# A change to a kernel

A Trainium2 kernel in raw Bass. Each change is traced through the code before it is run; then its result is given, and at the end why.

## The inputs

From the reference program:

~~~python
D_MODEL = 1024
BATCH = 1
SEQ = 1024
DEPTH = 1
CHUNK = 64
Q_BLOCK = 128
EPS = 1e-6
MIX_WIDTH = D_MODEL
SB_HEAD_DIM = 64
SB_HEADS = (MIX_WIDTH // 2) // SB_HEAD_DIM
SB_WIDTH = SB_HEADS * SB_HEAD_DIM
MLA_V = 64
MLA_HEADS = (MIX_WIDTH - SB_WIDTH) // MLA_V
MLA_WIDTH = MLA_HEADS * MLA_V
MLA_NOPE = 64
MLA_ROPE = 32
MLA_Q_RANK = 384
MLA_KV_RANK = 256
ROPE_THETA = 10000.0
IN_SPLITS = (SB_WIDTH, SB_WIDTH, SB_WIDTH, MLA_Q_RANK, MLA_KV_RANK, MLA_ROPE)
IN_WIDTH = sum(IN_SPLITS)
MEM_TOKENS = 256
MEM_HEADS = 4
MEM_HEAD_DIM = D_MODEL // MEM_HEADS
N_GROUPS = 4
EXPERTS_PER_GROUP = 4
N_EXPERTS = N_GROUPS * EXPERTS_PER_GROUP
EXPERT_TOP_K = 2
EXPERT_FF = 512
kernel_name = "hybrid_stickbreak_mla_mem_hmoe_layer"
~~~

The reference program's inputs, by name, type and shape:

~~~text
x: float32 [1, 1024, 1024]
mem: float32 [1, 256, 1024]
positions: int32 [1, 1024]
norm_mix_g: float32 [1024]
w_in: float32 [1024, 2208]
mla_q_norm_g: float32 [384]
w_uq: float32 [384, 768]
mla_kv_norm_g: float32 [256]
w_ukv: float32 [256, 1024]
mla_qn_g: float32 [64]
mla_qr_g: float32 [32]
mla_kn_g: float32 [64]
mla_kr_g: float32 [32]
sb_out_g: float32 [512]
mla_out_g: float32 [512]
w_o: float32 [1024, 1024]
norm_mem_g: float32 [1024]
mem_src_g: float32 [1024]
w_mq: float32 [1024, 1024]
w_mkv: float32 [1024, 2048]
mem_qhead_g: float32 [256]
mem_khead_g: float32 [256]
w_mo: float32 [1024, 1024]
norm_moe_g: float32 [1024]
w_group: float32 [1024, 4]
b_group: float32 [4]
w_router: float32 [1024, 16]
b_router: float32 [16]
w_gate: float32 [16, 1024, 512]
w_up: float32 [16, 1024, 512]
w_down: float32 [16, 512, 1024]
~~~

## The kernel

This version passes the check below. Parts that the changes do not touch are left out, as marked.

~~~python
import math
import numpy as np
import concourse.bass as bass
from concourse import mybir
from contextlib import ExitStack
F32 = mybir.dt.float32
F32R = mybir.dt.float32r
BF16 = mybir.dt.bfloat16
I32 = mybir.dt.int32
ACT = mybir.ActivationFunctionType
ALU = mybir.AluOpType
AX = mybir.AxisListType
P = 128
SEQ, DM, MEM = 1024, 1024, 256
T, DC, MT = SEQ // P, DM // P, MEM // P
EPS = 1e-6
HEADS, HD = 8, 64
PAIRS = HEADS // 2
# ... lines 19 to 22 left out
SBW = HEADS * HD
# ... lines 24 to 26 left out
MH, MHD = 4, 256
NG, EG = 4, 4
NE, FF = NG * EG, 512
FC = FF // P
GRP = 4
# ... lines 32 to 35 left out
TAB = SLOTS + 2
PARTS = 4
BIG = 64.0
class Steps:
    def __init__(self, eng, own):
        self.eng, self.own, self.counts, self.last = eng, own, {}, None
    def __call__(self, ins, sem=None):
        sem = self.own if sem is None else sem
        self.counts[sem.name] = self.counts.get(sem.name, 0) + 1
        ins.then_inc(sem, 1)
        self.last = (sem, self.counts[sem.name])
    def settle(self):
        self.eng.wait_ge(*self.last)
def blocks(kind, u):
    return GRP * (UNITS[kind][u][1] + 1)
GROUPS = (("w_v", 2 * SBW, SBW), ("w_q", 0, SBW), ("w_k", SBW, SBW), ("w_cq", MLA0, QR), ("w_ckv", MLA0 + QR, KVR + ROPE),
# ... lines 52 to 58 left out
ORDER = [*range(T)]
FIRST = {"sb": 1, "mla": 0}
def row(kind, n):
    u, k = divmod(n, ROWS)
    first = 1 if kind == "sb" or u < PAIRS else 0
    return u, (k // 2 + first) % GRP, k % 2
ROW_STEPS = {("sb", 8): {-1: (0, 1), 0: (2,), 2: (3,), 3: (4,), 4: (5,), 5: (6,), 6: (7,)},
# ... lines 66 to 68 left out
             ("mla", "last short"): {j: (2 * j, 2 * j + 1) for j in range(4)}}
SCORE_STEPS = {("sb", 8): {0: (2, 3), 3: (4, 5), 5: (6, 7)},
# ... lines 71 to 73 left out
               ("mla", "last short"): {j: (2 * j + 2, 2 * j + 3) for j in range(3)}}
def plan(table, kind, u):
    return table[kind, "last short" if kind == "mla" and u == PAIRS - 1 else blocks(kind, u)]
# ... lines 77 to 82 left out
def transposition_rounds():
    rounds = []
    def add(kind, key, engine, n=2):
        for half in range(n):
            rounds.append(((kind, key, half), engine))
# ... lines 88 to 113 left out
    for j in range(T):
        if j == T - 1:
            add("hT", 0, "dve")
        add("stats", j, "dve", 1)
    for j in range(T - 1):
        add("mqT", j, "act")
        add("hT", j + 1, "dve")
        if j >= 1:
# ... lines 122 to 129 stand in the diff
        add("router", j, "dve", 1)
    add("rank", 0, "dve", 1)
    return rounds
def moe_layer(nc, x, mem, positions, norm_mix_g, w_in, mla_q_norm_g, w_uq, mla_kv_norm_g, w_ukv,
              mla_qn_g, mla_qr_g, mla_kn_g, mla_kr_g, sb_out_g, mla_out_g, w_o, norm_mem_g,
              mem_src_g, w_mq, w_mkv, mem_qhead_g, mem_khead_g, w_mo, norm_moe_g, w_group, b_group,
              w_router, b_router, w_gate, w_up, w_down, out, debug=None):
    ROUNDS = transposition_rounds()
    ROUND = {key: i for i, (key, _) in enumerate(ROUNDS)}
    LAST = {(kind, u): ROUND[kind, u, blocks(kind, u) - 1, 1] for kind in ("sb", "mla") for u in range(N_UNITS)}
    EMPTIED = []
    seen = {"act": 0, "dve": 0}
    for _, engine in ROUNDS:
        seen[engine] += 1
        EMPTIED.append((engine, seen[engine]))
# ... lines 145 to 150 left out
    with ctx:
        def sem(name):
            return ctx.enter_context(nc.semaphore(name))
        def small(name, shape, dt=F32):
            return ctx.enter_context(nc.sbuf_tensor(name, shape, dt))
        ARENA = 50720
        arena = small("arena", [P, ARENA])
        base = nc.sbuf_base - 4 * ARENA
        def over(name, dt, at, *dims):
            assert at + math.prod(dims) <= ARENA
            return nc.alloc_sbuf_tensor_at(name, [P, *dims], dt, offset=base + 4 * at)
        psum = ctx.enter_context(nc.psum_tensor("psum", [P, 8, 512], F32))
        def cut(at, *dims):
            n = math.prod(dims)
            assert at + n <= ARENA
            v = arena[:, at:at + n]
# ... lines 167 to 179 left out
        for g, (name, _, n) in enumerate(GROUPS):
            at = 24576 if g % 2 else 16384
            w_raw.append(cut(at, DC, n))
            w_split.append((over(name + "_high", F32R, at + DC * n, DC, n), over(name + "_rest", F32R, at, DC, n)))
# ... lines 184 to 200 left out
        def row_buffers(kind, first, second):
            bufs = {}
            for b, at in ((0, first), (1, second)):
                for r in range(GRP):
                    n = P * (GRP + r + 1)
                    if b == 0 or not last_row(kind, r):
                        for a in range(2):
                            bufs[r, a, b] = cut(at, n)
                            at += n
# ... lines 210 to 224 left out
        p_short, at = {}, 44288
        for b in range(2):
            for r in range(GRP):
                for a in range(2):
                    if b == 0 and r in (0, 3):
                        p_short[r, a, b] = cut(39424 + (P * GRP if r == 0 else 0) * 2 + P * (r + 1) * a, P * (r + 1))
                    else:
                        p_short[r, a, b] = cut(at, P * (r + 1))
                        at += P * (r + 1)
# ... lines 234 to 239 left out
        wmq_split = (over("w_mq_high", F32R, 32768, DC, DM), over("w_mq_rest", F32R, 24576, DC, DM))
        mvo_raw = over("mvo_raw", F32, 0, DC, DM)
        mvo_split = (over("mvo_high", F32R, 16384, DC, DM), over("mvo_rest", F32R, 0, DC, DM))
# ... lines 243 to 246 left out
        h1T = (over("h1T_high", F32R, 40960, DC, P), over("h1T_rest", F32R, 41984, DC, P))
        h1T_first = (h1T[0], over("h1T_rest_of_tile_0", F32R, 43008, DC, P))
        mq_sb = cut(43008, DM)
        mqT = cut(44032, DC, P)
        mp = cut(45056, MH, MEM)
        mpT = (over("mem_probs_high", F32R, 45056, DC, P), over("mem_probs_rest", F32R, 46080, DC, P))
        tn = mq_sb
        tT = mqT
# ... lines 255 to 266 left out
        mp_last = cut(40960, MH, MEM)
        eq, og, sel, sel2, o1, o2, o12 = (cut(40960 + T * EG * i, T, EG) for i in range(7))
        by_group = cut(41184, T * EG, NG)
# ... lines 270 to 280 left out
        ident = small("ident", [P, P])
        before = small("before", [P, P])
# ... lines 283 to 285 left out
        rtmp = small("rtmp", [P, 5, P])
        mix_sum = rtmp[:, 0:2, :]
        lane = rtmp[:, 2, :]
        slot_no = rtmp[:, 3, 0:TAB]
# ... lines 290 to 301 left out
        kr_all = rtmp[:, 3:5, :].rearrange("p a (b c) -> p (a b) c", c=ROPE)
# ... lines 303 to 317 left out
        m4 = small("m4", [P, MH])
        v4 = small("v4", [P, MH])
        sc = small("sc", [P, MH])
        mmx = small("mmx", [P, MH])
        mnb = small("mnb", [P, MH])
        mrs = small("mrs", [P, MH])
        mri = small("mri", [P, MH])
# ... lines 325 to 331 stand in the diff
        extra = cut(48768, NE)
        ends_0 = cut(48784, NE + 1)
        ends = ends_0[:, 1:NE + 1]
        s4 = cut(48896, 3, T, EG)
        tie4 = small("tie4", [P, EG])
        slotf = small("slotf", [P, SLOTS])
# ... lines 338 to 371 left out
        s_t = sem("transposition_bank_full")
        s_te = {"act": sem("transposition_bank_emptied_by_act"), "dve": sem("transposition_bank_emptied_by_dve")}
# ... lines 374 to 377 left out
        s_wmo = [sem(f"w_mo_loaded{h}") for h in range(MH)]
# ... lines 379 to 407 left out
        s_wql = sem("w_mq_rest_ready")
        s_mvo = [sem(f"mvo_reloaded{i}") for i in range(4)]
        s_mvh = sem("mvo_high_ready")
        s_mvl = sem("mvo_rest_ready")
# ... lines 412 to 417 left out
        s_om = sem("mix_product")
        s_h1 = sem("half_of_mix_added")
        s_h1q = sem("h1_mean_square")
        s_hth1 = sem("h1T_high_ready")
        s_mph = sem("mem_probs_high_ready")
        s_msc = sem("mem_scores_full")
# ... lines 424 to 429 stand in the diff
        s_mop = sem("mem_output_product")
        s_h2 = sem("h2_ready")
        s_h2q = sem("h2_mean_square")
        s_tn = sem("moe_input_ready")
        s_tnd = sem("moe_input_stored")
        s_wr = sem("router_loaded")
# ... lines 436 to 473 left out
        s_act = sem("act_own")
# ... lines 475 to 478 left out
        def bank(i):
            return psum[:, i, :]
# ... lines 481 to 487 left out
        def pair(i):
            return psum[:, 2 * i:2 * i + 2, :].rearrange("p a b -> p (a b)")
        def out_pair(n):
            return pair((2, 1, 3)[n % 3])
        def mix_of(a, j):
            return mix_split[a][:, j % 2, :, :] if j else mix_first[a][:, :, :]
        def scores_of(kind, n):
            if kind == "mla" and n < ROWS * PAIRS:
                return bank(2 + n % 4)
            return pair(1 + n % 2)
        @block.sync
        def _(sp):
            def rows(t):
                return slice(t * P, (t + 1) * P)
            def load_tile(n):
                if n >= XIN:
                    sp.wait_ge(s_t, ROUND[("x", n - XIN, 1)] + 1)
# ... lines 505 to 518 left out
            first = chunks(w_in, GROUPS[0][1], GROUPS[0][1] + SBW)
            for i in range(4):
                sp.dma_start(w_raw[0][:, 2 * i:2 * i + 2, :], first[:, 2 * i:2 * i + 2, :]).then_inc(s_w0[i], 16)
# ... lines 522 to 526 left out
            with nc.allow_non_contiguous_dma(reason="small gain vectors laid along the partitions"):
# ... lines 528 to 541 left out
                sp.dma_start(wr[:, :, 0:NG], w_group.rearrange("(c p) e -> p c e", p=P)).then_inc(s_wr, 16)
                sp.dma_start(wr[:, :, NG:NG + NE], w_router.rearrange("(c p) e -> p c e", p=P)).then_inc(s_wr, 16)
                sp.dma_start(br[:, 0:NG], b_group.partition_broadcast(P)).then_inc(s_wr, 16)
                sp.dma_start(br[:, NG:NG + NE], b_router.partition_broadcast(P)).then_inc(s_wr, 16)
# ... lines 546 to 564 left out
            sp.wait_ge(s_te["act"], EMPTIED[ROUND[("mk", 1, 1)]][1])
# ... lines 566 to 595 left out
            for i in range(4):
                sp.dma_start(mvo_raw[:, 2 * i:2 * i + 2, :],
                             mvo_dram[:, 2 * DM * i:2 * DM * (i + 1)].rearrange("p (a b) -> p a b", a=2)).then_inc(s_mvo[i], 16)
            for j in range(T):
                if j == T - 2:
                    sp.wait_ge(s_mq, T)
# ... lines 602 to 620 left out
            last = sp.snap(n_slots - 1)
# ... lines 622 to 632 left out
        def _(pool):
# ... lines 634 to 667 left out
            whole = rtmp[:, 4, :].bitcast(I32)
# ... lines 669 to 708 left out
        def _(act):
# ... lines 710 to 713 left out
            def empty(key, dst, src):
                i = ROUND[key]
                act.wait_ge(s_t, i + 1)
                do(act.activation(dst, src, ACT.Copy), s_te["act"])
# ... lines 718 to 730 left out
            def input_high(key, dst):
                for half in range(2):
                    i = ROUND[(*key, half)]
                    act.wait_ge(s_t, i + 1)
# ... lines 735 to 761 left out
            def down_turned(kind, i):
                j = ROUND[(kind, i, 0)]
                act.wait_ge(s_t, j + 1)
                first, n = (0, 3) if kind == "cq" else (3, 2)
# ... lines 766 to 853 left out
            def mem_key_turned(m):
                for half in range(2):
                    j = ROUND[("mk", m, half)]
                    act.wait_ge(s_t, j + 1)
# ... lines 858 to 883 left out
            def attention(kind, bufs, s_done, one):
# ... lines 885 to 894 left out
                for u in range(N_UNITS):
# ... lines 896 to 902 left out
                    for j in range(-1, blocks(kind, u)):
# ... lines 904 to 910 left out
                        if kind == "mla" and u >= PAIRS and j in (2, 5):
# ... lines 912 to 914 left out
                            do(act.activation(wo_split[0][:, c, :], wo_raw[:, c, :], ACT.Copy, scale=gmix[:, c:c + 1]), s_woh)
# ... lines 916 to 918 left out
            def up_turned(kind, i):
                for half in range(2):
                    j = ROUND[(kind, i, half)]
                    act.wait_ge(s_t, j + 1)
                    do(act.activation((mkT_h if kind == "kf" else mqT_h)[0:QK, 4 * half:4 * half + 4, i * P:(i + 1) * P],
                                      bank(j % 2)[0:QK, :].rearrange("p (a b) -> p a b", a=4), ACT.Copy,
                                      scale=gk96[0:QK, 0:1] if kind == "kf" else 1.0), s_te["act"])
            for i in range(T):
                if i < T:
# ... lines 928 to 932 left out
                    if i >= 3:
                        act.wait_ge(s_t, ROUND[("kf", i - 3, 1)] + 1)
                    for half in range(2):
                        hs = slice(4 * half, 4 * half + 4)
                        kv = bank(6 + half).rearrange("p (a b) -> p a b", a=4)
                        do(act.activation(sq_k[:, i % 2, hs, :], kv[:, :, 0:NOPE], ACT.Square, scale=rkv))
                        do(act.activation(kf[:, hs, 0:NOPE], kv[:, :, 0:NOPE], ACT.Copy, scale=rkv))
                        do(act.activation(v_mla[:, i, 4 * half * HD:(4 * half + 4) * HD].rearrange("p (a b) -> p a b", a=4),
                                          kv[:, :, NOPE:NOPE + HD], ACT.Copy, scale=rkv), s_q3 if half else None)
                if i >= 2:
                    up_turned("kf", i - 2)
                if i < T:
                    act.wait_ge(s_p3, 2 * i + 2)
                    if i >= 3:
                        act.wait_ge(s_t, ROUND[("qf", i - 3, 1)] + 1)
                    for half in range(2):
                        hs = slice(4 * half, 4 * half + 4)
                        src = bank(4 + half)[:, 0:4 * QK].rearrange("p (a b) -> p a b", a=4)
                        do(act.activation(sq_q[:, i % 2, hs, :], src, ACT.Square, scale=rq))
                        do(act.activation(qf[:, hs, :], src, ACT.Copy, scale=rq), s_q3 if half else None)
                if i >= 2:
                    up_turned("qf", i - 2)
            def exps(n):
# ... lines 956 to 959 left out
                if before_ >= 0:
                    act.wait_ge(s_t, LAST["mla", before_] + 1)
# ... lines 962 to 965 left out
            def tile_of(j):
                return slice(ORDER[j] * P, (ORDER[j] + 1) * P)
            def mix_high_and_square(j):
                do(act.activation(mix_of(0, j), mixT[:, :, tile_of(j)], ACT.Copy), s_mxh)
# ... lines 970 to 973 left out
            def wide(key2, dst, sem_=None):
                for half in range(2):
                    i = ROUND[(*key2, half)]
                    act.wait_ge(s_t, i + 1)
                    do(act.activation(dst[:, 4 * half:4 * half + 4, :].rearrange("p a b -> p (a b)"), bank(i % 2), ACT.Copy),
                       sem_ if sem_ is not None else s_te["act"])
            def mean_square_of(j, to, sem_):
                do(act.activation(junk_b[:, 0:DM].rearrange("p (a b) -> p a b", a=DC), mixT[:, :, tile_of(j)],
                                  ACT.Square, scale=DM ** -0.5, accum_out=to), sem_)
                do.settle()
            def high(s, part, used, steps=range(PARTS)):
# ... lines 985 to 988 left out
                for c in steps:
                    k = slice(n * c, n * c + n)
                    act.activation(split[part][0][:, k, :], stage[part][:, k, :], ACT.Copy).then_inc(s_hi[part], 1)
            act.wait_ge(s_t, LAST["mla", N_UNITS - 1] + 1)
            act.wait_ge(s_pos, 32)
            for j in range(T):
# ... lines 995 to 1001 left out
                if j >= 2:
                    act.wait_ge(s_h1, 2 * (j - 1))
                    mean_square_of(j - 2, mst[:, j - 2:j - 1], s_h1q)
                act.wait_ge(s_wmq[j], 16)
                do(act.activation(wmq_split[0][:, j, :], wmq_raw[:, j, :], ACT.Copy, scale=ghq[:, j:j + 1]), s_wqh)
            wide(("hT", 0), h1T[0], s_hth1)
# ... lines 1008 to 1026 stand in the diff
                    do(act.activation(dst[:, h, :], pair(2)[:, MEM * h:MEM * (h + 1)], ACT.Exp, scale=sc[:, h:h + 1],
                                      bias=mnb[:, h:h + 1], accum_out=mrs[:, h:h + 1]), s_me)
            for j in range(T - 1):
                if j >= 2:
                    act.wait_ge(s_t, ROUND[("router", j - 2, 0)] + 1)
                wide(("mqT", j), mqT)
                wide(("hT", j + 1), h1T[0], s_hth1)
# ... lines 1034 to 1044 stand in the diff
            act.wait_ge(s_mop, T - 1)
            wide(("pT", T - 1), mpT[0], s_mph)
            act.wait_ge(s_h2, T - 1)
            mean_square_of(T - 2, m2[:, 0:1], s_h2q)
            wide(("tT", T - 2), tT)
            high(0, 0, None)
            def last_squares(half):
# ... lines 1052 to 1057 left out
            act.wait_ge(s_t, ROUND[("router", T - 2, 0)] + 1)
            last_squares(1)
            wide(("tT", T - 1), tT)
            act.wait_ge(s_rt, 1)
            act.wait_ge(s_hg, 2)
            do(act.activation(tn, tn, ACT.Copy, scale=rt2[:, 0:1]), s_tn)
# ... lines 1064 to 1066 left out
            def rows_high(s):
                for half in range(2):
                    act.wait_ge(s_xt, 2 * s + 1 + half)
                    act.activation(xT[0][:, 4 * half:4 * half + 4, :].rearrange("p a b -> p (a b)"), bank(half),
                                   ACT.Copy).then_inc(s_xh, 1)
# ... lines 1072 to 1078 left out
            with act.Fori(0, n_slots) as s:
# ... lines 1080 to 1082 left out
                for half in range(2):
                    act.wait_ge(s_ht, 2 * s + 1 + half)
                    act.activation(hTe[0][:, 2 * half:2 * half + 2, :].rearrange("p a b -> p (a b)"),
                                   bank(5 - 2 * half)[:, 0:2 * P], ACT.Copy).then_inc(s_hth, 1)
# ... lines 1087 to 1092 left out
                for half in range(2):
                    act.activation(ysb[:, 512 * half:512 * half + 512], bank(6 + half), ACT.Copy).then_inc(s_yo, 1)
                high(s + 1, 1, None, (1, 2, 3))
        @block.vector
        def _(dve):
            do = Steps(dve, s_dve)
            def one(ins, sem_=None):
                do(ins, sem_)
                do.settle()
            def rsqrt(y, v, sem_=None):
# ... lines 1103 to 1117 left out
                one(dve.tensor_tensor(y, y, w, ALU.mult), sem_)
            def rotate(v, cos_, sin_):
                n = v.shape[1]
                a, b = v[:, :, 0:HALF], v[:, :, HALF:ROPE]
                t0, t1, t2 = (rtmp[:, i, 0:n * HALF].rearrange("p (a b) -> p a b", a=n) for i in range(3))
# ... lines 1123 to 1125 left out
                do(dve.tensor_tensor(a, t0, t1, ALU.subtract))
                one(dve.tensor_tensor(b, b, cos_, ALU.mult))
                one(dve.tensor_tensor(b, b, t2, ALU.add))
            def rstds(pair_):
                dve.wait_ge(s_sq, 2 * pair_ + 2)
                c = slice(2 * pair_, 2 * pair_ + 2)
                one(dve.tensor_scalar(ms[:, c], ms[:, c], EPS, None, ALU.add))
                rsqrt(rr[:, c], ms[:, c], s_rr)
            def input_rest(key, split_):
                for half in range(2):
                    i = ROUND[(*key, half)]
                    v = (slice(None), slice(4 * half, 4 * half + 4), slice(key[1] * P, (key[1] + 1) * P))
# ... lines 1138 to 1154 left out
            def angles():
# ... lines 1156 to 1169 left out
                def wrap(v, w, sem_=None):
# ... lines 1171 to 1174 left out
                    one(dve.tensor_scalar(v, v, PI, -PI, ALU.min, ALU.max), sem_)
# ... lines 1176 to 1245 left out
            def out_rows(kind, u, s_prod, s_copied, chunk0):
# ... lines 1247 to 1249 left out
                if kind == "sb":
                    last = v_lastT[:, p, GRP * g:GRP * g + GRP].unsqueeze(2).to_broadcast([P, GRP, P])
# ... lines 1252 to 1255 left out
            dve.wait_ge(s_te["act"], EMPTIED[ROUND["last_values", 0, 0]][1])
            for n in range(ROWS * N_UNITS):
# ... lines 1258 to 1263 left out
                if before_ >= 0:
                    dve.wait_ge(s_t, LAST["sb", before_] + 1)
# ... lines 1266 to 1314 left out
            def w_o_rest(u):
                for c in range(2 * (u - PAIRS), 2 * (u - PAIRS) + 2):
                    dve.wait_ge(s_woh, c + 1)
                    do(dve.scalar_tensor_tensor(out=wo_split[1][:, c, :], in0=wo_raw[:, c, :], scalar=gmix[:, c:c + 1],
                                                in1=wo_split[0][:, c, :].bitcast(F32), op0=ALU.mult, op1=ALU.subtract), s_wol)
            def maxima(n):
                L = P * (row("mla", n)[1] + 1)
                src = psum[:, 2 + n % 4:4 + n % 4, :]
                both = slice(n % 4, n % 4 + 2)
# ... lines 1324 to 1327 left out
            def scale_both(n):
                both = slice(n % 4, n % 4 + 2)
# ... lines 1330 to 1357 left out
            def rest(s, part, steps):
                n = (DC if part < 2 else FC) // PARTS
                for c in steps:
                    k = slice(n * c, n * c + n)
                    dve.wait_ge(s_hi[part], PARTS * s + c + 1)
                    ins = dve.tensor_tensor(split[part][1][:, k, :], stage[part][:, k, :],
                                            split[part][0][:, k, :].bitcast(F32), ALU.subtract)
                    if c % 2:
                        ins.then_inc(s_lo[part], 1)
            def tile_of(j):
                return slice(ORDER[j] * P, (ORDER[j] + 1) * P)
            def turned_rest(key, dst, ready, n):
                for half in range(2):
                    i = ROUND[(*key, half)]
                    dve.wait_ge(ready, 2 * n + half + 1)
                    v = slice(4 * half, 4 * half + 4)
                    do(dve.tensor_tensor(dst[1][:, v, :], bank(i % 2).rearrange("p (a b) -> p a b", a=4),
                                         dst[0][:, v, :].bitcast(F32), ALU.subtract), s_te["dve"])
            def mix_rest(j):
                dve.wait_ge(s_mxh, j + 1)
                do(dve.tensor_tensor(mix_of(1, j), mixT[:, :, tile_of(j)], mix_of(0, j).bitcast(F32), ALU.subtract), s_mxl)
# ... lines 1379 to 1390 left out
            for j in range(T):
                if j == T - 1:
                    turned_rest(("hT", 0), h1T_first, s_hth1, 0)
                i_ = ROUND["stats", j, 0]
                dve.wait_ge(s_t, i_ + 1)
                one(dve.tensor_scalar(st2[:, :], bank(i_ % 2)[:, 0:2], 1.0 / SBW, EPS, ALU.mult, ALU.add), s_te["dve"])
# ... lines 1397 to 1406 left out
                one(dve.scalar_tensor_tensor(out=h1v, in0=part_bank(2 * j + 1), scalar=r2[:, 1:2], in1=h1v,
                                             op0=ALU.mult, op1=ALU.add), s_h1)
                if j + 2 < T:
                    mix_rest(j + 2)
                dve.wait_ge(s_wqh, j + 1)
                do(dve.scalar_tensor_tensor(out=wmq_split[1][:, j, :], in0=wmq_raw[:, j, :], scalar=ghq[:, j:j + 1],
# ... lines 1413 to 1419 stand in the diff
            def h2_made(j):
                dve.wait_ge(s_mop, j + 1)
                h2v = h2[:, :, tile_of(j)]
                one(dve.tensor_tensor(h2v, pair(3).rearrange("p (a b) -> p a b", a=DC), h2v, ALU.add), s_h2)
            def moe_input(j):
                dve.wait_ge(s_h2q, j + 1)
                one(dve.tensor_scalar(m2[:, :], m2[:, :], EPS, None, ALU.add))
                rsqrt(rt2[:, :], m2[:, :])
                if j + 1 < T:
                    dve.wait_ge(s_t, ROUND[("mqT", j + 1, 1)] + 1)
                if j >= 1:
                    dve.wait_ge(s_tnd, 16 * j)
                do(dve.scalar_tensor_tensor(out=tn.rearrange("p (a b) -> p a b", a=DC), in0=h2[:, :, tile_of(j)],
# ... lines 1433 to 1439 stand in the diff
            dve.wait_ge(s_h1q, T)
# ... lines 1441 to 1454 stand in the diff
                one(dve.tensor_reduce(mmx[:, :], pair(2).rearrange("p (a b) -> p a b", a=MH), AX.X, ALU.max))
                one(dve.tensor_tensor(mmx[:, :], mmx[:, :], sc[:, :], ALU.mult))
                do(dve.tensor_scalar(mnb[:, :], mmx[:, :], -1.0, None, ALU.mult), s_mnb)
            def probabilities(j, v):
                dve.wait_ge(s_me, MH * (j + 1))
# ... lines 1460 to 1476 stand in the diff
            do(dve.tensor_copy(marks[:, T, :], tiny[:, 0:1].to_broadcast([P, NE])))
            do(dve.memset(ends_0[:, 0:1], 0.0))
            probabilities(T - 1, mp_last)
            h2_made(T - 2)
            turned_rest(("pT", T - 1), mpT, s_mph, T - 1)
            moe_input(T - 2)
            logits(T - 2)
            rest(0, 0, (0, 1))
            last = tile_of(T - 1)
            def last_h2(half):
                v = slice(4 * half, 4 * half + 4)
# ... lines 1488 to 1491 left out
                one(dve.tensor_tensor(h2[:, v, last], bank(2 + half).rearrange("p (a b) -> p a b", a=4), h2[:, v, last],
# ... lines 1493 to 1495 left out
                do(dve.tensor_tensor(tn[:, 512 * half:512 * half + 512].rearrange("p (a b) -> p a b", a=4), h2[:, v, last],
# ... lines 1497 to 1503 left out
            logits(T - 1)
            do.settle()
            gl = lg[:, :, 0:NG]
# ... lines 1507 to 1516 left out
            def outer(dst, group, expert):
                return dve.tensor_tensor(dst.rearrange("p t (g e) -> p t g e", g=NG), group.unsqueeze(3).to_broadcast([P, T, NG, EG]),
                                         expert.unsqueeze(2).to_broadcast([P, T, NG, EG]), ALU.mult)
            one(dve.tensor_reduce(gmax, gl, AX.X, ALU.max))
            first_of(gmax, gl, og)
            one(dve.tensor_tensor(by_group.rearrange("p (t e) g -> p t e g", t=T),
                                  lg[:, :, NG:NG + NE].rearrange("p t (g e) -> p t e g", g=NG),
                                  og.unsqueeze(2).to_broadcast([P, T, EG, NG]), ALU.mult))
# ... lines 1525 to 1532 left out
            do(dve.tensor_tensor(s4[:, 1, :, :], gl, over(gmax, NG), ALU.subtract))
            one(dve.tensor_tensor(rsm[:, 7, :], top2, top1, ALU.subtract), s_lgd)
            do(outer(mark[:, 0:T, :], og, o1))
            one(outer(mark[:, T:2 * T, :], og, o2))
            j = ROUND[("rank", 0, 0)]
            dve.wait_ge(s_t, j + 1)
# ... lines 1539 to 1543 left out
            one(dve.scalar_tensor_tensor(out=place, in0=along(ends_0[:, 0:NE]), scalar=float(P), in1=ranks,
                                         op0=ALU.mult, op1=ALU.add), s_te["dve"])
# ... lines 1546 to 1556 left out
            for c in range(2):
                v = slice(c * T, c * T + T)
# ... lines 1559 to 1561 left out
                for v in (slice(c * T, c * T + T // 2), slice(c * T + T // 2, c * T + T)):
# ... lines 1563 to 1590 left out
            def rows_rest(s):
                for half in range(2):
                    v = slice(4 * half, 4 * half + 4)
                    dve.wait_ge(s_xh, 2 * s + 1 + half)
                    dve.tensor_tensor(xT[1][:, v, :], bank(half).rearrange("p (a b) -> p a b", a=4),
                                      xT[0][:, v, :].bitcast(F32), ALU.subtract).then_inc(s_xl, 1)
# ... lines 1597 to 1603 left out
            with dve.Fori(0, n_slots) as s:
                for half, full in enumerate((s_ua, s_ub)):
                    cols = slice(256 * half, 256 * half + 256)
# ... lines 1607 to 1612 left out
                for half in range(2):
                    v = slice(2 * half, 2 * half + 2)
                    dve.wait_ge(s_hth, 2 * s + 1 + half)
                    dve.tensor_tensor(hTe[1][:, v, :], bank(5 - 2 * half)[:, 0:2 * P].rearrange("p (a b) -> p a b", a=2),
                                      hTe[0][:, v, :].bitcast(F32), ALU.subtract).then_inc(s_htl, 1)
# ... lines 1618 to 1623 left out
        def _(pe):
            def begin(key):
                i = ROUND[key]
                if i >= 2:
                    engine, count = EMPTIED[i - 2]
                    pe.wait_ge(s_te[engine], count)
                return bank(i % 2)
            def turn(key, blocks):
                dst = begin(key)
                at = 0
                for src in blocks:
                    rows = src.shape[-1]
                    mm = pe.transpose(dst[0:rows, at:at + P], src, ident[:, :])
                    at += P
                mm.then_inc(s_t, 1)
            def product(dst, pairs_, sem_=None):
                n = len(pairs_)
                for i, (a, b) in enumerate(pairs_):
                    mm = pe.matmul(dst, a, b, start=(i == 0), stop=(i == n - 1))
                if sem_ is not None:
                    mm.then_inc(sem_, 1)
            def halves(pair_, lhs, rhs, sem_, n=DC):
                for half in range(2):
                    product(bank(2 * pair_ + half), [(lhs(k), rhs(k, half)) for k in range(n)],
                            sem_ if half else None)
            def split_product(dst, n, lhs, rhs, sem_=None, ks=None, ready=None):
                for k in (range(n) if ks is None else ks):
                    if ready is not None:
                        pe.wait_ge(s_wl, ready + k + 1)
                    for i, (a, b) in enumerate(((0, 0), (0, 1), (1, 0))):
                        mm = pe.matmul(dst, lhs(a, k), rhs(b, k), start=(k == 0 and i == 0), stop=(k == n - 1 and i == 2))
                if sem_ is not None:
                    mm.then_inc(sem_, 1)
            def project(g, i, ks=range(DC)):
# ... lines 1658 to 1661 left out
                ready = DC * g if i == 0 else None
# ... lines 1663 to 1686 left out
            def x_split(t):
                pe.wait_ge(s_te["dve"], EMPTIED[ROUND[("x", t, 1)]][1])
# ... lines 1689 to 1700 left out
            for p in range(PAIRS):
                mm = pe.transpose(dst[:, p * T:(p + 1) * T], v_last[:, p * P:(p + 1) * P], ident[0:T, 0:T])
            mm.then_inc(s_t, 1)
# ... lines 1704 to 1710 left out
            def mem_split(m):
                pe.wait_ge(s_te["dve"], EMPTIED[ROUND[("mem", m, 1)]][1])
# ... lines 1713 to 1747 left out
            def attention(kind, rows, bufs, s_full, s_free, s_ready, s_prod, s_copied, scores, value, between):
                def weigh(u, j):
# ... lines 1750 to 1752 left out
                    pe.wait_ge(s_te["act"], EMPTIED[i][1])
# ... lines 1754 to 1759 left out
                def score(u, ks):
# ... lines 1761 to 1763 left out
                    last, deep = rows_[-1][0], 2
                    if kind == "mla" and last <= ROWS * PAIRS:
                        deep = 3 if last == ROWS * PAIRS else 4
                    if last >= deep:
                        pe.wait_ge(s_free, last + 1 - deep)
                    if kind == "mla" and last == ROWS * PAIRS + ROWS - 2:
                        pe.wait_ge(s_te["act"], EMPTIED[ROUND["qf", T - 1, 1]][1])
                    for at in range(0, L, 512):
                        for n, r, a in rows_:
                            end = min(L, at + 512)
                            lhs, rhs = scores(p, a, GRP * g + r)
                            mm = pe.matmul(scores_of(kind, n)[:, at:end], lhs, rhs(at, end), start=True, stop=True)
                            if end == L:
                                mm.then_inc(s_full, 1)
# ... lines 1778 to 1785 left out
                for u in range(N_UNITS):
# ... lines 1787 to 1790 left out
                    for j in range(nj):
                        r0 = max(0, j - GRP * g)
                        for a in range(2):
                            dst = begin((kind, u, j, a))
                            for r in range(r0, GRP):
                                mm = pe.transpose(dst[:, r * P:(r + 1) * P], rows(u, r, a)[:, j * P:(j + 1) * P], ident[:, :])
                            mm.then_inc(s_t, 1)
# ... lines 1798 to 1814 left out
            pe.wait_ge(s_te["act"], EMPTIED[ROUND[("mk", MT - 1, 1)]][1])
# ... lines 1816 to 1820 left out
            half_of = lambda a: slice(HD * a, HD * a + HD)
# ... lines 1822 to 1831 left out
            for i in range(T):
                at = slice(i * P, (i + 1) * P)
                if i >= 1:
                    pe.wait_ge(s_q3, 2 * i - 1)
                for half in range(2):
                    product(bank(6 + half), [(cT[:, 3 + k, at], w_kv[k][half]) for k in range(2)],
# ... lines 1838 to 1843 left out
                for half in range(2):
                    product(bank(4 + half)[:, 0:4 * QK],
                            [(cT[:, k, at], w_q[:, k, 4 * QK * half:4 * QK * (half + 1)]) for k in range(3)],
# ... lines 1847 to 1856 left out
            pe.wait_ge(s_te["act"], EMPTIED[ROUND[("qf", GRP - 1, 1)]][1])
# ... lines 1858 to 1860 left out
            def split_half(dst, n, lhs, w, cols, ks, sem_=None, ready=None):
                for k in ks:
                    if ready is not None:
                        pe.wait_ge(ready, k + 1)
                    for i, (a, b) in enumerate(((0, 0), (0, 1), (1, 0))):
                        mm = pe.matmul(dst, lhs[a][:, k, :], w[b][:, k, cols], start=(k == ks[0] and k % n == 0 and i == 0),
                                       stop=(k % n == n - 1 and i == 2))
                if sem_ is not None:
                    mm.then_inc(sem_, 1)
            def turn_tile(kind, j):
                at = slice(ORDER[j] * P, (ORDER[j] + 1) * P)
                for half in range(2):
                    turn((kind, j, half), [mixT[:, 4 * half + c, at] for c in range(4)])
            first, second = slice(0, 512), slice(512, 1024)
            pe.wait_ge(s_e, 8 * HEADS)
            for j in range(T):
                pe.wait_ge(s_mxl, j + 1)
                if j == T - 1:
                    turn_tile("hT", 0)
                lhs = [mix_of(a, j) for a in range(2)]
                for part in range(2):
# ... lines 1882 to 1886 left out
                    for half in range(2):
                        split_half(out_pair(n)[:, 512 * half:512 * half + 512], 4, lhs, wo_split, (first, second)[half],
                                   range(4 * part, 4 * part + 4), s_om if half else None,
                                   s_wol if j == 0 and half == 0 else None)
                    if part == 0:
                        pe.wait_ge(s_msq, j + 1)
                        dst = begin(("stats", j, 0))
                        for c in range(2):
# ... lines 1895 to 1908 stand in the diff
                    pe.wait_ge(s_te["act"], EMPTIED[ROUND[("tT", j, half)]][1])
                    for k in range(4 * half, 4 * half + 4):
# ... lines 1911 to 1921 stand in the diff
                    pe.wait_ge(s_mk1, 16)
                if j >= 1:
                    pe.wait_ge(s_me, MH * j)
                pe.wait_ge(s_te["act"], EMPTIED[ROUND[("mqT", j, 1)]][1])
                for h in range(MH):
                    product(pair(2)[:, MEM * h:MEM * (h + 1)],
                            [(mqT[:, 2 * h + c, :], mkT1[:, 2 * h + c, :]) for c in range(2)],
                            s_msc if h == MH - 1 else None)
            def turn_probabilities(j, v):
                pe.wait_ge(s_mp, j + 1)
                for half in range(2):
                    turn(("pT", j, half), [v[:, 2 * half + c // 2, (c % 2) * P:(c % 2 + 1) * P] for c in range(4)])
            for j in range(T - 1):
# ... lines 1935 to 1941 stand in the diff
                turn_probabilities(j, mp)
                split_half(bank(3), DC, h1T, wmq_split, second, range(4, DC), s_mq)
# ... lines 1944 to 1955 stand in the diff
            split_half(bank(6), DC, mpT, mvo_split, first, range(6, DC))
            split_half(bank(7), DC, mpT, mvo_split, second, range(DC), s_mop)
            turn_probabilities(T - 1, mp_last)
            pe.wait_ge(s_h2, T - 1)
            turn_tile("tT", T - 2)
            split_done("pT", T - 1, 0)
            split_half(bank(2), DC, mpT, mvo_split, first, range(4))
            split_done("pT", T - 1, 1)
            split_half(bank(2), DC, mpT, mvo_split, first, range(4, DC), s_half)
            route(T - 2)
            split_half(bank(3), DC, mpT, mvo_split, second, range(DC), s_mop)
            at = slice(ORDER[T - 1] * P, (ORDER[T - 1] + 1) * P)
            for half in range(2):
                pe.wait_ge(s_h2, T + half)
                turn(("tT", T - 1, half), [mixT[:, 4 * half + c, at] for c in range(4)])
            route(T - 1)
            pe.wait_ge(s_rm, 1)
            dst = begin(("rank", 0, 0))
            pe.matmul(dst[:, 0:(T + 1) * NE], before_r, marks.rearrange("p t e -> p (t e)"), start=True, stop=False)
            for t in range(T):
                mm = pe.matmul(dst[:, (t + 1) * NE:(T + 1) * NE].rearrange("p (t e) -> p t e", e=NE), ones_r,
                               marks[:, t, :].unsqueeze(1).to_broadcast([P, T - t, NE]), start=False, stop=(t == T - 1))
            mm.then_inc(s_t, 1)
            for c in range(2 * T):
                if c % (T // 2) == 0:
                    pe.wait_ge(s_ab, c // (T // 2) + 1)
                mm = pe.matmul(bank(6)[:, 0:TAB], onehot[:, c, :], token_at[:, c, :], start=(c == 0), stop=(c == 2 * T - 1))
            mm.then_inc(s_tab, 1)
            def share_table(cs):
                for c in cs:
                    mm = pe.matmul(bank(7)[:, 0:2 * TAB], onehot[:, c, :], share_at[:, c, :, :].rearrange("p a s -> p (a s)"),
                                   start=(c == 0), stop=(c == 2 * T - 1))
                return mm
            def rows_in(s):
                pe.wait_ge(s_xg, 16 * s + 16)
                for half in range(2):
                    for c in range(4):
                        at = (4 * half + c) * P
                        mm = pe.transpose(bank(half)[:, c * P:(c + 1) * P], xg[:, at:at + P], ident[:, :])
                    mm.then_inc(s_xt, 1)
# ... lines 1996 to 1999 left out
            pe.wait_ge(s_te["dve"], EMPTIED[ROUND[("rank", 0, 0)]][1])
# ... lines 2001 to 2004 left out
            with pe.Fori(0, n_slots) as s:
# ... lines 2006 to 2011 left out
                for half, full in enumerate((s_ua, s_ub)):
                    cols = slice(256 * half, 256 * half + 256)
                    for part in range(2):
                        if half == 0:
                            weights(s, 1, part)
                        split_product(bank(3 + half)[:, 0:256], DC, rows, lambda b, k: split[1][b][:, k, cols],
                                      full if part else None, range(4 * part, 4 * part + 4))
                for half in range(2):
                    pe.wait_ge(s_h, 2 * s + 1 + half)
                    for c in range(2):
                        at = (2 * half + c) * P
                        mm = pe.transpose(bank(5 - 2 * half)[:, c * P:(c + 1) * P], hrow[:, at:at + P], ident[:, :])
                    mm.then_inc(s_ht, 1)
# ... lines 2025 to 2054 left out
~~~

## The check

Each version is built for the chip and then run in the instruction-level simulator with its race detector on. The run must end, and the outputs must be finite and agree with the reference within bounds. A version can fail by a data race, a semaphore race, a deadlock, NaN or inf, wrong values, a read of memory that it has not written, or a refusal by the build. The simulator fills memory that was never written with NaN and refuses most reads of bytes that still belong to an earlier tile.

## Change 1, to the kernel above

~~~diff
--- before.py
+++ after.py
@@ -122,8 +122,11 @@
             add("tT", j - 1, "act")
         add("pT", j, "dve")
         if j >= 1:
-            add("router", j - 1, "dve", 1)
+            add("router", j - 1, "act", 1)
+            if j < T - 2:
+                add("logits", j - 1, "dve", 1)
     add("mqT", T - 1, "act")
+    add("logits", T - 3, "dve", 1)
     add("pT", T - 1, "dve")
     for j in (T - 2, T - 1):
         add("tT", j, "act")
@@ -325,7 +328,11 @@
         m2 = singles[:, 1:2]
         m2_last = mst[:, 2 * T:2 * T + 2]
         rt2 = singles[:, 2:3]
-        wr = small("wr", [P, DC, NG + NE])
+        STRIP = 32
+        wr_all = small("wr", [P, DC * (NG + NE) + STRIP - NG - NE])
+        wr = wr_all[:, 0:DC * (NG + NE)].rearrange("p (a b) -> p a b", a=DC)
+        strips = rtmp[:, 0, :]
+        choose = rtmp[:, 1, 0:NG + NE]
         br = small("br", [P, NG + NE])
         lg = small("lg", [P, T, NG + NE])
         rsm = cut(48640, 16, T)
@@ -424,6 +431,8 @@
         s_mnb = sem("mem_maximum_ready")
         s_me = sem("mem_exp_ready")
         s_mp = sem("mem_probabilities_ready")
+        s_mqf = sem("mem_query_first_half")
+        s_cho = sem("choice_of_strips_made")
         s_mq = sem("mem_query_product")
         s_mqo = sem("mem_query_copied")
         s_mqs = sem("mem_query_scale_ready")
@@ -1008,19 +1017,29 @@
             for j in (T - 2, T - 1):
                 act.wait_ge(s_h1, 2 * (j + 1))
                 mean_square_of(j, mst[:, j:j + 1], s_h1q)
-            def query_squares(j):
-                act.wait_ge(s_mq, j + 1)
-                for h in range(MH):
+            def query_squares(j, half):
+                act.wait_ge((s_mqf, s_mq)[half], j + 1)
+                for h in (2 * half, 2 * half + 1):
                     do(act.activation(junk_b[:, 0:MHD], pair(1)[:, MHD * h:MHD * (h + 1)], ACT.Square,
                                       scale=MHD ** -0.5, accum_out=m4[:, h:h + 1]))
                     do.settle()
+            def query_copied(j, half):
+                if j == 0:
+                    act.wait_ge(s_mq, 1)
                 if j >= 2:
                     act.wait_ge(s_tnd, 16 * (j - 1))
-                do(act.activation(mq_sb, pair(1), ACT.Copy), s_mqo)
-            for c in range(DC):
-                act.wait_ge(s_mvo[c // 2], 16)
-                do(act.activation(mvo_split[0][:, c, :], mvo_raw[:, c, :], ACT.Copy), s_mvh)
-            query_squares(0)
+                cols = slice(512 * half, 512 * half + 512)
+                do(act.activation(mq_sb[:, cols], pair(1)[:, cols], ACT.Copy), s_mqo)
+            def mvo_high(cs):
+                for c in cs:
+                    act.wait_ge(s_mvo[c // 2], 16)
+                    do(act.activation(mvo_split[0][:, c, :], mvo_raw[:, c, :], ACT.Copy), s_mvh)
+            mvo_high((0, 1))
+            query_squares(0, 0)
+            mvo_high((2, 3))
+            query_copied(0, 0)
+            query_squares(0, 1)
+            query_copied(0, 1)
             def exponentials(j, dst):
                 act.wait_ge(s_mnb, j + 1)
                 for h in range(MH):
@@ -1034,11 +1053,22 @@
                 if j >= 1:
                     act.wait_ge(s_h2, j)
                     mean_square_of(j - 1, m2[:, 0:1], s_h2q)
+                if j == 0:
+                    mvo_high((4, 5))
                 exponentials(j, mp)
+                if j == 0:
+                    mvo_high((6, 7))
                 if j >= 1:
                     wide(("tT", j - 1), tT)
                 wide(("pT", j), mpT[0], s_mph)
-                query_squares(j + 1)
+                for half in range(2):
+                    query_squares(j + 1, half)
+                    query_copied(j + 1, half)
+                if j >= 1:
+                    i = ROUND["router", j - 1, 0]
+                    if j >= 2:
+                        act.wait_ge(s_t, ROUND["logits", j - 2, 0] + 1)
+                    empty(("router", j - 1, 0), strips, bank(i % 2)[:, 0:P])
             act.wait_ge(s_t, ROUND[("router", T - 3, 0)] + 1)
             wide(("mqT", T - 1), mqT)
             exponentials(T - 1, mp_last)
@@ -1413,7 +1443,7 @@
                                             in1=wmq_split[0][:, j, :].bitcast(F32), op0=ALU.mult, op1=ALU.subtract), s_wql)
             r1, r1sq = rst[:, 0:T], rst[:, T:2 * T]
             def query_scale(j):
-                dve.wait_ge(s_mqo, j + 1)
+                dve.wait_ge(s_mqo, 2 * j + 2)
                 one(dve.tensor_scalar(v4[:, :], m4[:, :], r1sq[:, j:j + 1], EPS, ALU.mult, ALU.add))
                 rsqrt(sc[:, :], v4[:, :])
                 one(dve.tensor_scalar(sc[:, :], sc[:, :], r1[:, j:j + 1], MHD ** -0.5, ALU.mult, ALU.mult))
@@ -1433,7 +1463,7 @@
                                             scalar=rt2[:, 0:1], in1=moe_g.rearrange("p (a b) -> p a b", a=DC),
                                             op0=ALU.mult, op1=ALU.mult), s_tn)
             def logits(j):
-                i = ROUND[("router", j, 0)]
+                i = ROUND["logits" if j < T - 2 else "router", j, 0]
                 dve.wait_ge(s_t, i + 1)
                 do(dve.scalar_tensor_tensor(out=lg[:, ORDER[j], :], in0=bank(i % 2)[:, 0:NG + NE], scalar=rt2[:, 0:1],
                                             in1=br[:, :], op0=ALU.mult, op1=ALU.add), s_te["dve"])
@@ -1441,14 +1471,20 @@
             one(dve.tensor_scalar(r1sq, mst[:, 0:T], EPS, None, ALU.add))
             rsqrt(r1, r1sq)
             one(dve.tensor_tensor(r1sq, r1, r1, ALU.mult))
+            def mvo_rest(cs):
+                for c in cs:
+                    dve.wait_ge(s_mvh, c + 1)
+                    do(dve.tensor_tensor(mvo_split[1][:, c, :], mvo_raw[:, c, :], mvo_split[0][:, c, :].bitcast(F32),
+                                         ALU.subtract), s_mvl)
+            mvo_rest(range(4))
+            query_scale(0)
             dve.wait_ge(s_wr, 64)
+            do(dve.memset(wr_all[:, DC * (NG + NE):], 0.0))
             do(dve.tensor_tensor(wr[:, :, :], wr[:, :, :], gmoe[:, :].unsqueeze(2).to_broadcast([P, DC, NG + NE]), ALU.mult),
                s_wrs)
-            for c in range(DC):
-                dve.wait_ge(s_mvh, c + 1)
-                do(dve.tensor_tensor(mvo_split[1][:, c, :], mvo_raw[:, c, :], mvo_split[0][:, c, :].bitcast(F32),
-                                     ALU.subtract), s_mvl)
-            query_scale(0)
+            for i in range(1, P // STRIP):
+                here = ident[:, STRIP * i:STRIP * i + NG + NE]
+                one(dve.tensor_tensor(choose, ident[:, 0:NG + NE] if i == 1 else choose, here, ALU.add), s_cho)
             dve.wait_ge(s_moeg, 16)
             def softmax_maximum(j):
                 dve.wait_ge(s_msc, j + 1)
@@ -1460,17 +1496,20 @@
                 one(dve.reciprocal(mri[:, :], mrs[:, :]))
                 do(dve.tensor_tensor(v, v, mri[:, :].unsqueeze(2).to_broadcast([P, MH, MEM]), ALU.mult), s_mp)
             for j in range(T - 1):
+                if j >= 2:
+                    logits(j - 2)
                 if j >= 1:
                     h2_made(j - 1)
                 turned_rest(("hT", j + 1), h1T, s_hth1, j + 1)
                 softmax_maximum(j)
+                if j == 0:
+                    mvo_rest(range(4, DC))
                 if j >= 1:
                     moe_input(j - 1)
                 probabilities(j, mp)
                 turned_rest(("pT", j), mpT, s_mph, j)
-                if j >= 1:
-                    logits(j - 1)
                 query_scale(j + 1)
+            logits(T - 3)
             softmax_maximum(T - 1)
             do(dve.tensor_copy(ones_r, ones[:, :]))
             do(dve.tensor_copy(before_r, before[:, :]))
@@ -1895,14 +1934,29 @@
                             product(dst[:, c:c + 1], [(mix_sum[:, c, :], ones[:, 0:1])], s_t if c else None)
             def split_done(kind, j, half):
                 pe.wait_ge(s_te["dve"], EMPTIED[ROUND[(kind, j, half)]][1])
-            def whole(pair_, lhs, w, sem_, kind, j, ready=None, last=range(4, DC)):
+            def whole(pair_, lhs, w, sem_, kind, j, ready=None, last=range(4, DC), first_sem=None):
                 split_done(kind, j, 0)
                 split_half(bank(2 * pair_), DC, lhs, w, first, range(4), None, ready)
                 split_done(kind, j, 1)
-                split_half(bank(2 * pair_), DC, lhs, w, first, range(4, DC), None, ready)
+                split_half(bank(2 * pair_), DC, lhs, w, first, range(4, DC), first_sem, ready)
                 split_half(bank(2 * pair_ + 1), DC, lhs, w, second, range(4))
                 if last:
                     split_half(bank(2 * pair_ + 1), DC, lhs, w, second, last, sem_)
+            def route_in_strips(j):
+                dst = begin(("router", j, 0))
+                for half in range(2):
+                    pe.wait_ge(s_te["act"], EMPTIED[ROUND[("tT", j, half)]][1])
+                    for i in range(P // STRIP):
+                        k = 4 * half + i
+                        at = (NG + NE) * k
+                        mm = pe.matmul(dst[STRIP * i:STRIP * i + STRIP, 0:P], wr_all[:, at:at + STRIP], tT[:, k, :],
+                                       start=(half == 0), stop=(half == 1))
+                mm.then_inc(s_t, 1)
+            def add_strips(j):
+                pe.wait_ge(s_te["act"], EMPTIED[ROUND["router", j, 0]][1])
+                if j == 0:
+                    pe.wait_ge(s_cho, P // STRIP - 1)
+                product(begin(("logits", j, 0))[:, 0:NG + NE], [(strips, choose)], s_t)
             def route(j):
                 dst = begin(("router", j, 0))
                 for half in range(2):
@@ -1911,11 +1965,11 @@
                         mm = pe.matmul(dst[:, 0:NG + NE], tT[:, k, :], wr[:, k, :], start=(k == 0), stop=(k == DC - 1))
                 mm.then_inc(s_t, 1)
             pe.wait_ge(s_h1, 2 * T - 2)
-            whole(1, h1T_first, wmq_split, s_mq, "hT", 0, s_wql)
+            whole(1, h1T_first, wmq_split, s_mq, "hT", 0, s_wql, first_sem=s_mqf)
             pe.wait_ge(s_h1, 2 * T)
             def turn_query(j):
-                pe.wait_ge(s_mqo, j + 1)
-                for half in range(2):
+                for half in range(2):
+                    pe.wait_ge(s_mqo, 2 * j + 1 + half)
                     turn(("mqT", j, half), [mq_sb[:, (4 * half + c) * P:(4 * half + c + 1) * P] for c in range(4)])
             def memory_scores(j):
                 if j == 0:
@@ -1935,7 +1989,7 @@
                 turn_query(j)
                 turn_tile("hT", j + 1)
                 memory_scores(j)
-                whole(1, h1T, wmq_split, s_mq, "hT", j + 1, None, ())
+                whole(1, h1T, wmq_split, s_mq, "hT", j + 1, None, (), s_mqf)
                 if j >= 1:
                     pe.wait_ge(s_h2, j)
                     turn_tile("tT", j - 1)
@@ -1944,12 +1998,15 @@
                 if j == 1:
                     pe.wait_ge(s_wrs, 1)
                 if j >= 1:
-                    route(j - 1)
+                    route_in_strips(j - 1)
                 if j < T - 2:
                     whole(3, mpT, mvo_split, s_mop, "pT", j, s_mvl if j == 0 else None)
+                    if j >= 1:
+                        add_strips(j - 1)
             split_done("pT", T - 2, 0)
             split_half(bank(6), DC, mpT, mvo_split, first, range(4))
             turn_query(T - 1)
+            add_strips(T - 3)
             split_done("pT", T - 2, 1)
             split_half(bank(6), DC, mpT, mvo_split, first, range(4, 6))
             memory_scores(T - 1)
~~~

### Trace

1. Hunks in order.
   - Rounds: "router" j-1 becomes an act round. New dve rounds "logits" 0..4 sit in the loop, and "logits" 5 sits between mqT 7 and pT 7.
   - Buffers: `wr_all` is 8*20+12 = 172 words, `strips` is rtmp row 0, `choose` is rtmp row 1. `s_mqf` and `s_cho` are new.
   - ACT: squares and copies of the query run by halves of banks 2 and 3. `mvo_high` is split, and router rounds are emptied into `strips`.
   - DVE: `query_scale` waits 2j+2, `mvo_rest` is split, `wr_all` gets a padding memset, `choose` is built, `logits` moves.
   - PE: `whole` takes `first_sem`; `route_in_strips` and `add_strips` are new; `turn_query` waits by half.

2. Does the PE order match the round order? With T=8, PE iteration 1 runs mqT 1, hT 2, tT 0, pT 1, router 0, then `whole(3, ...)`, then logits 0. Iteration 5 ends with router 4, logits 4. Iteration 6 ends with router 5; after the loop come `turn_query(T - 1)`, `add_strips(T - 3)`, and pT 7. The list gives router 5, mqT 7 twice, logits 5, pT 7, which agrees. Tiles 6 and 7 use `route`, whose rounds remain dve.

3. `EMPTIED` counts assume each engine empties in round order. ACT does mqT j, tT j-1, router j-1, and the last is at the iteration's end, after `wide(("pT", j), ...)`, which uses `s_mph`. DVE does hT, pT, and then logits j-2 first in iteration j, before hT j+1. Trip 2: logits 0 follows pT 1 and precedes hT 3. After trip 6, logits 5 follows pT 6 and precedes pT 7. Both counts hold.

4. Can the two-bank ring lock up?
   - Middle trip: mqT(j+1, 0) waits for ACT to empty router j-1. Ahead of that, ACT needs `s_mq` j+2, which PE raises before the route, and `s_tnd` 16j, fed by DVE `moe_input(j-1)` before `probabilities`. Neither needs a later PE round.
   - mqT(j+1, 1) waits for logits j-1 on DVE, which stands behind `query_scale(j + 1)`, needing `s_mqo` 2j+4 from ACT copies that precede the router emptying.
   - Tail: mqT(7,0) needs pT(6,1), mqT(7,1) needs router 5, logits 5 needs mqT(7,0), pT(7,1) needs logits 5. DVE runs `logits(T - 3)` before `softmax_maximum(T - 1)`, and PE runs `add_strips(T - 3)` before the scores. No cycle.

5. First trip with the split mvo work. ACT: chunks 0,1; `s_mqf` 1; chunks 2,3; `s_mq` 1; two copies. DVE `mvo_rest(range(4))` needs `s_mvh` 4, then `query_scale(0)` needs `s_mqo` 2. PE raises `s_mqf` and `s_mq` without needing mvo. In trip 0, ACT does chunks 4,5 and waits `s_mnb` 1; DVE gives it in `softmax_maximum(0)`, before asking for `s_mvh` 5..8. ACT then reaches chunks 6,7. PE's `s_mvl` waits come in `whole(3, ...)`, after pT 0, so they can be satisfied.

6. Does the early half copy overwrite something live? `mq_sb` at 43008 is also the rest part of `h1T_first`. `query_copied(0, 0)` waits `s_mq` 1, the last product that reads it. In trip j, query j+1 is copied after `wide(("mqT", j), mqT)` saw both turns of the old query. For j+1 >= 2 the wait `s_tnd` 16j covers the store of `tn` for tile j-1. `moe_input(j-1)` itself waits for mqT(j,1). The overlap is ordered.

7. PSUM in that half split: `s_mqf` is raised by the last product of bank 2, so ACT reads bank 2 while PE writes bank 3. `s_mq` guards bank 3. PE next writes bank 2 for query j+1 only after `turn_query(j)` has waited 2j+1 and 2j+2. The final values, `s_mqf` 8 and `s_mqo` 16, meet the waits. `m4` is rewritten in trip j after ACT's `s_mnb` wait, which follows DVE's `query_scale(j)`.

8. Strip operands. The stationary operand `wr_all[:, at:at+32]` is [128,32] and the moving `tT[:, k, :]` is [128,128]; the output is partitions 32i..32i+31, columns 0..127. The largest end is 140+32 = 172, the exact size. Starts 0, 32, 64 and 96 are the column tiles the Trainium skill allows in its TensorE page. Both inputs are F32.

9. Do the four groups destroy each other's partial sums? k=0..3 each start in their own quadrant, and k=4..7 add there. The PSUM page says first_mm clears only the written quadrants of the bank, and that different column tiles may share a bank. All use the full row range, so no row-tile conflict arises. The last matmul raises `s_t`; the TensorE page has matmuls finishing in program order.

10. Could rows 20..31 of a strip carry NaN? They hold products with the next chunk's 12 columns, and at k=7 with the padding, zeroed by `dve.memset(wr_all[:, DC * (NG + NE):], 0.0)`. That precedes the multiply raising `s_wrs` on the same in-order queue, and PE waits `s_wrs` 1 at j == 1. Values are finite. `choose[p, e]` is one at p = 32i+e, e < 20, so those rows get weight zero.

11. `choose`: i=1 adds ident columns 0..19 and 32..51, then 64..83 and 96..115, each settled. `s_cho` reaches 3 = P // STRIP - 1, awaited for j == 0. `add_strips` computes strips.T @ choose = [128 tokens, 20], the layout `logits` reads.

12. rtmp rows 0 and 1 are also `mix_sum`. DVE passed `s_t` of stats 7 before writing `choose`, and ACT's first `strips` write follows later rounds. The printed pool views are rows 2, 3 and 4. The body of `rsqrt` is left out, and so are the pool lines; no printed line puts their scratch in rows 0 or 1. `strips` for router j-1 is written after `ROUND["logits", j - 2, 0] + 1`, and read after the act emptying count.

13. Is `rt2` still tile j's at the later `logits`? In trip j, logits(j-2) runs before `moe_input(j - 1)`; logits(5) runs after moe_input(5) and before moe_input(6). The scale is right. `tT`, the same bytes as `mqT`, is rewritten for j >= 2 only after `s_t` of router j-2, and for mqT 7 after router 5.

14. Banks of the new rounds: router j takes the bank of pT(·,0) after DVE emptied it, logits the other after pT(·,1), or after mqT(7,0) in the tail. Each has one reader, behind `s_t`. `h1T` is rewritten after the second-half wait `s_mq` on ACT and after `s_mqo` on DVE. The tensor `wr` grows by 48 bytes; the full total cannot be formed from the printed lines. Two semaphores more.

15. Weighing: no fault was met. The riskiest new access is the strip product into quadrants of one bank with its junk rows; `start=(half == 0), stop=(half == 1)` per quadrant and the padding memset close it. What is left is the unseen use of rtmp rows 0 and 1 and the unseen space total. The forecast is a pass.

Verdict before the run: it passes the check (chance of passing: 85 in 100).

### Result

The version passed the check. It also gave the right result on a Trainium2 chip.

## Why change 1 passed

A near version failed with a data race:

~~~text
RaceCondition: Single-core race (core 0)
WRITE(arena) without proper synchronization with prior op READ(h1T_rest_of_tile_0_86) which is PE instruction #3023, but this WRITE is only synchronized with PE instructions through #3020.
Prior Instruction I-9557 :  PE Matmult out=[dt.float32@psum_set+1536:[[4096, 128], [1, 512]]] in=[dt.float32r@w_mq_high_75_set+512:[[8192, 128], [1, 512]], dt.float32r@h1T_rest_of_tile_0_86_set:[[1024, 128], [1, 128]]] start_tensor_calc=False stop_tensor_calc=False tile_size=(128, 128) tile_position=(0, 0) 
[cut]
~~~

From that version to this one:

~~~diff
--- before.py
+++ after.py
@@ -1018,5 +1018,5 @@
                 act.wait_ge(s_h1, 2 * (j + 1))
                 mean_square_of(j, mst[:, j:j + 1], s_h1q)
-            def query_half(j, half):
+            def query_squares(j, half):
                 act.wait_ge((s_mqf, s_mq)[half], j + 1)
                 for h in (2 * half, 2 * half + 1):
@@ -1024,4 +1024,7 @@
                                       scale=MHD ** -0.5, accum_out=m4[:, h:h + 1]))
                     do.settle()
+            def query_copied(j, half):
+                if j == 0:
+                    act.wait_ge(s_mq, 1)
                 if j >= 2:
                     act.wait_ge(s_tnd, 16 * (j - 1))
@@ -1033,7 +1036,9 @@
                     do(act.activation(mvo_split[0][:, c, :], mvo_raw[:, c, :], ACT.Copy), s_mvh)
             mvo_high((0, 1))
-            query_half(0, 0)
+            query_squares(0, 0)
             mvo_high((2, 3))
-            query_half(0, 1)
+            query_copied(0, 0)
+            query_squares(0, 1)
+            query_copied(0, 1)
             def exponentials(j, dst):
                 act.wait_ge(s_mnb, j + 1)
@@ -1057,6 +1062,7 @@
                     wide(("tT", j - 1), tT)
                 wide(("pT", j), mpT[0], s_mph)
-                query_half(j + 1, 0)
-                query_half(j + 1, 1)
+                for half in range(2):
+                    query_squares(j + 1, half)
+                    query_copied(j + 1, half)
                 if j >= 1:
                     i = ROUND["router", j - 1, 0]
~~~

The easiest place to break is `mq_sb`. `mq_sb = cut(43008, DM)` covers the same bytes as `h1T_rest_of_tile_0`, which also starts at 43008 with DC * P = 1024 words. `s_mqf` is raised by the last product into bank 2, while the products into bank 3 still read that rest. So `s_mqf` makes bank 2 safe to read, but does not free `mq_sb`.

The near version copied the first half of query 0 after `s_mqf` alone. Its message names a write to `arena` against a matmul at `psum_set+1536`, which is bank 3, reading `h1T_rest_of_tile_0_86` with `w_mq_high_75_set+512`. That is k = 0 of the second half. Three matmuls are issued per k and the third reads the rest, which fits #3023 against a known #3020. The printed part of the message gives no instruction for the write. The lines that differ only move the half copies and make those of query 0 wait for `s_mq`, while the squares keep their wait, so the write is the first half copy of query 0.

In the passing version `if j == 0:` with `act.wait_ge(s_mq, 1)` puts the copy behind the last product of both halves. The squares of the first half read bank 2 and do not write `mq_sb`, so they keep the early `s_mqf`. Later tiles read `h1T`, whose rest at 41984 ends at 43008, so they need no such wait. The deciding rule comes from the code's offsets and the message: a write on one engine must be ordered after every earlier read of the shared bytes by another engine, here by the wait for `s_mq`.

The trace in hindsight. The forecast was right. Step 6 decided it: it named the overlap at 43008 and closed it with `query_copied(0, 0)` waiting for `s_mq` 1, the very line the near version lacked. 

Recounted: 8*20+12 = 172 words and a last strip ending at 140+32 = 172; `s_cho` 3; `s_mqf` 8; `s_mqo` 16; 48 bytes of growth in the tensor `wr`.

Step 12 rested on left-out bodies of `rsqrt` and the pool code, and step 14 on an unseen space total. The build settles the space total; for the other doubt, the race detector and the comparison of the outputs together met no fault in this version. The strips in one bank and their junk rows also gave the right result on the chip.

To carry over. When a wait is split so that a consumer may start after half of a product, check its destination as well as its source: if it overlaps an operand of the half still running, reads may start early but the write must wait for the last product that reads the shared bytes.
